# A change to a kernel

A Trainium2 kernel in Tile. Each change is traced through the code before it is run; then its result is given, and at the end why.

## The inputs

From the reference program:

~~~python
D_MODEL = 1024
BATCH = 1
SEQ = 256
DEPTH = 2
DEC_BATCH = 1
DEC_SEQ = 1024
PAST_LEN = 256
GRID_W = 64
EPS = 1e-6
H_A = 8
Q_LORA = 256
KV_LORA = 128
NOPE = 64
ROPE = 32
V_A = 64
D_A = H_A * V_A
ROPE_FREQ = ROPE // 4
ROPE_THETA = 10000.0
Q_BLOCK = 128
H_B = 4
DK_B = 128
DV_B = 128
D_B = H_B * DV_B
CONV_K = 3
CHUNK = 64
D_MIX = D_A + D_B
IN_SIZES = (Q_LORA, KV_LORA, ROPE, D_A, H_B * DK_B, H_B * DK_B, H_B * DV_B, D_B, 2 * H_B, 2 * H_B)
IN_DIM = Q_LORA + KV_LORA + ROPE + D_A + 2 * H_B * DK_B + H_B * DV_B + D_B + 4 * H_B
kernel_name = "hybrid_mla_gdn_diffusion_step"
F32 = jnp.float32
_drawn_inputs = setup_inputs
def setup_inputs(seed: int = 0) -> dict:
    key = jax.random.key(seed)
    ks = jax.random.split(key, 24)
    nrm = lambda k, shape, s: jax.random.normal(k, shape, F32) * s
    dt = jnp.exp(jax.random.uniform(ks[20], (DEPTH, 2, H_B), F32, np.log(1e-3), np.log(1e-1)))
    return {
        "x_prompt": nrm(ks[0], (BATCH, SEQ, D_MODEL), 1.0),
        "x_sample": nrm(ks[1], (DEC_BATCH, DEC_SEQ, D_MODEL), 1.0),
        "cache_ckv": nrm(ks[2], (DEC_BATCH, DEPTH, PAST_LEN, KV_LORA), 1.0),
        "cache_kpe": nrm(ks[3], (DEC_BATCH, DEPTH, PAST_LEN, ROPE), 1.0),
        "state_gdn": nrm(ks[4], (DEC_BATCH, DEPTH, 2, H_B, DK_B, DV_B), 0.1),
        "c": nrm(ks[5], (DEC_BATCH, D_MODEL), 1.0),
        "c_ctx": nrm(ks[6], (D_MODEL,), 1.0),
        "norm_w": 1.0 + nrm(ks[7], (DEPTH, D_MODEL), 0.02),
        "w_ada": nrm(ks[8], (DEPTH, D_MODEL, 3 * D_MODEL), D_MODEL ** -0.5),
        "b_ada": nrm(ks[9], (DEPTH, 3 * D_MODEL), 0.02),
        "w_in": nrm(ks[10], (DEPTH, D_MODEL, IN_DIM), D_MODEL ** -0.5),
        "q_a_norm": 1.0 + nrm(ks[11], (DEPTH, Q_LORA), 0.02),
        "w_qb": nrm(ks[12], (DEPTH, Q_LORA, H_A * (NOPE + ROPE)), Q_LORA ** -0.5),
        "kv_a_norm": 1.0 + nrm(ks[13], (DEPTH, KV_LORA), 0.02),
        "w_kvb": nrm(ks[14], (DEPTH, KV_LORA, H_A * (NOPE + V_A)), KV_LORA ** -0.5),
        "conv_w": nrm(ks[15], (DEPTH, CONV_K, 3 * H_B * DK_B), CONV_K ** -0.5),
        "a_log": jnp.log(jax.random.uniform(ks[16], (DEPTH, 2, H_B), F32, 1.0, 16.0)),
        "dt_bias": dt + jnp.log(-jnp.expm1(-dt)),
        "o_norm": 1.0 + nrm(ks[17], (DEPTH, DV_B), 0.02),
        "w_out": nrm(ks[18], (DEPTH, D_MIX, D_MODEL), D_MIX ** -0.5),
        "final_norm": 1.0 + nrm(ks[19], (D_MODEL,), 0.02),
    }
def setup_inputs(seed=0):
    import zlib
    import numpy as np
    out = dict(_drawn_inputs(seed))
    spreads = {}
    factors = {'cache_ckv': 4.987,
     'cache_kpe': 8.0,
     'q_a_norm': 8.0,
     'o_norm': 6.249,
     'final_norm': 2.829}
    for name, (base, spread) in spreads.items():
        noise = np.random.default_rng([zlib.crc32(name.encode()), seed]).standard_normal(out[name].shape)
        drawn = base * np.exp(spread * noise) if base else spread * noise
        out[name] = __import__('jax').numpy.asarray(drawn.astype(out[name].dtype))
    for name, factor in factors.items():
        out[name] = (out[name] * factor).astype(out[name].dtype)
    return out
~~~

## The kernel

This version passes the check below. Parts that the changes do not touch are left out, as marked.

~~~python
from collections import deque
from contextlib import ExitStack, contextmanager
import numpy as np
import concourse.bass as bass
from concourse import mybir
F32 = mybir.dt.float32
F32R = mybir.dt.float32r
AF = mybir.ActivationFunctionType
ALU = mybir.AluOpType
AX = mybir.AxisListType
PSUM = bass.MemoryType.PSUM
DRAM = bass.MemoryType.DRAM
P = 128
DM = 1024
KD = DM // P
SEQ = 256
NS = 1024
T = SEQ + NS
NT = T // P
PAST = 256
NK = T + PAST
DEPTH = 2
HA = 8
# ... lines 24 to 26 left out
SCALE = 96.0 ** -0.5
BLK = ((0, 256), (256, 512), (768, 512))
TP = T + 2
NEG = -1e30
XB = 6
# ... lines 32 to 43 stand in the diff
    def __init__(self, prio, gen, t):
        self.prio, self.gen, self.t = prio, gen, t
        self.q, self.wait = deque(), None
class Sched:
    CODE = {"PE": 0, "S": 1, "V": 2, "G": 3, "D": 4}
    LAT = (
        {"PE": 0, "S": 197, "V": 196, "G": 200, "D": 200},
        {"PE": 230, "S": 142, "V": 141, "G": 190, "D": 124},
# ... lines 52 to 64 left out
    half = None
# ... lines 66 to 68 left out
        self.flags = set()
        self.t = 0.0
    def add(self, prio, gen):
        Sched.push(lambda: self.th.append(Thread(prio, gen, self.t)))
    def flag(self, name):
        Sched.push(lambda: self.flags.add(name))
# ... lines 75 to 80 left out
    def run(self):
        while self.th:
            best = None
            for t in self.th:
# ... lines 85 to 92 left out
                elif t.wait is None or t.wait in self.flags:
                    r = t.t
                elif t.wait == "bank" and Sched.banks:
                    r = max(t.t, min(Sched.banks))
                else:
                    continue
                if best is None or (r, t.prio) < best[:2]:
                    best = (r, t.prio, t)
            assert best, [(t.gen, t.wait) for t in self.th]
            r, _, t = best
            if t.q:
# ... lines 104 to 110 stand in the diff
            Sched.active = t
            try:
                w = next(t.gen)
# ... lines 114 to 121 left out
    def side(self, prio):
        th, old = Thread(prio, iter(()), self.t), Sched.active
        self.th.append(th)
        Sched.active = th
        yield
        Sched.active = old
    @staticmethod
    def force(op):
        while op in op.thread.q:
# ... lines 131 to 156 left out
    def after(x, eng, slack=0):
# ... lines 158 to 161 left out
    def span(x):
# ... lines 163 to 172 left out
        lo = int(x.offset) % row
        hi = min(lo + sum(a * (b - 1) for a, b in (ap if dram else ap[1:])), row - 1)
        if x.space == PSUM:
            lo, hi = 0, row - 1
# ... lines 177 to 179 left out
class Op:
    def __init__(self, call, eng, ns, outs, ins):
        self.call, self.eng, self.ns = call, eng, ns
        self.outs, self.ins = [Sched.span(x) for x in outs], [Sched.span(x) for x in ins]
        self.thread = Sched.active
        self.half = outs[0].start_partition() if eng == "PE" and int(outs[0].shape[0]) <= 64 else None
# ... lines 186 to 191 left out
    def blocker(self):
        for n, _ in self.outs:
            for y in Sched.pending[n]:
                if y.seq < self.seq and y.thread is not self.thread:
                    return y
        for n, _ in self.ins:
            for y in Sched.pending[n]:
                if y.seq < self.seq and y.thread is not self.thread and n in y.names:
                    return y
    def start(self, slack=0):
        s, g = Sched.clk.get(self.eng, 0.0), self.eng
        for n, sp in self.ins:
# ... lines 204 to 209 left out
        for n, sp in self.outs:
# ... lines 211 to 216 left out
            if isinstance(p, str):
                s = max(s, Sched.after(max(Sched.wr[p]), g, slack), Sched.after(max(Sched.rd[p]), g, slack))
            elif p is not None:
                s = max(s, p)
        return s
    def emit(self):
        s = self.start()
        if self.eng == "PE":
# ... lines 225 to 234 stand in the diff
            Sched.busy.append((s, e))
        if self.eng == "D":
            e = Sched.bw = max(s + 1100, Sched.bw) + self.ns
        Sched.clk[self.eng] = s + self.issue if self.eng == "D" else e
        e = int(e) * 8 + Sched.CODE[self.eng]
        for n, sp in self.ins:
            r = Sched.rd[n]
            for a, b in sp:
                r[a:b] = [max(q, e) for q in r[a:b]]
        for n, sp in self.outs:
# ... lines 245 to 251 left out
class Eng:
    def __init__(self, eng, key):
        self.eng, self.key = eng, key
    def __getattr__(self, name):
        f = getattr(self.eng, name)
        def g(*a, **k):
            aps = [x for x in list(a[1:]) + list(k.values()) if hasattr(x, "start_partition")]
            acc = k.get("accum_out")
# ... lines 260 to 281 left out
    def ns(self, name, a, k, aps):
# ... lines 283 to 312 left out
        self.pool, self.bufs, self.t0 = pool, bufs, Sched.clk.get("PE", 0.0)
    def tile(self, shape, dtype, tag=None, name=None, bufs=None):
        k = dict(name=name)
        p = self.t0
        if tag is not None:
            k["tag"] = tag
            h = Sched.hist.setdefault((id(self), tag), [])
            b = bufs or self.bufs
            if len(h) >= b:
                p = h[-b]
                while Sched.pending.get(p):
                    Sched.force(Sched.pending[p][0])
        if bufs is not None:
            k["bufs"] = bufs
        t = self.pool.tile(shape, dtype, **k)
        Sched.span(t)
        Sched.pred[t.name] = p
        if tag is not None:
            h.append(t.name)
        return t
def body(tc, I, O):
# ... lines 334 to 338 left out
    Sched.banks, Sched.active, Sched.bw = [0.0] * 7, None, 0.0
    Sched.busy.clear()
    def open_pool(stack, name, bufs=1, **k):
        return Pool(stack.enter_context(tc.tile_pool(name=name, bufs=bufs, **k)), bufs)
    PE, V, S, G, SY = Eng(nc.tensor, "PE"), Eng(nc.vector, "V"), Eng(nc.scalar, "S"), Eng(nc.gpsimd, "G"), Eng(nc.sync, "D")
    GD = Eng(nc.gpsimd, "D")
    cp = open_pool(ctx, "cp")
    dp = open_pool(ctx, "dp", space=DRAM)
    pp = open_pool(ctx, "pp", bufs=7, space=PSUM)
    sp = open_pool(ctx, "sp", space=PSUM)
    def bank(name):
        yield "bank"
        Sched.banks.remove(min(Sched.banks))
        t = pp.pool.tile([P, 512], F32, tag="mm", name=name)
        Sched.span(t)
        return t
    def free(t):
        Sched.push(lambda: Sched.banks.append(Sched.after(max(Sched.wr[t.name] + Sched.rd[t.name]), "PE")))
# ... lines 357 to 364 left out
    Sched.spin = lambda: nc.tensor.matmul(spare, ident, ident, start=True, stop=True)
    twos = cp.tile([P, 64], F32, name="twos")
# ... lines 367 to 383 left out
    def late_const():
        for t, nm in ((cwl, "convw"), (tri, "tri"), (maskd, "maskd")):
            SY.dma_start(t, I[nm])
        SY.dma_start(adt.rearrange("p a b c -> p (a b c)"), I["adt"].to_broadcast([P, DEPTH * 16]))
    def late_math():
        V.tensor_scalar(cwh.rearrange("p a b c -> p (a b c)"), cwl.rearrange("p a b c -> p (a b c)"), 0.5, None, op0=ALU.mult)
        S.activation(neg_ea, adt[:, :, 0, :], AF.Exp)
        V.tensor_scalar(neg_ea, neg_ea, -1.0, None, op0=ALU.mult)
        V.tensor_scalar(onw, vecs[:, :, 11:12], 0.5, None, op0=ALU.mult)
    xs = dp.tile([T, DM], F32, name="xs")
    gates_d = dp.tile([8, P, T], F32, name="gates_d")
# ... lines 395 to 401 stand in the diff
    def rsqrt_act(out, in_, scale=1.0, bias=0.0):
        S.activation(out, in_, AF.Ln, scale=scale, bias=bias)
        S.activation(out, out, AF.Exp, scale=-0.5)
    def ada(l, s, half, load, msb):
        c0 = s * DM + half * 512
        pt = None
        for k in range(KD):
            w = yield from load(l, k, c0)
# ... lines 410 to 418 left out
        pt = yield from bank("modtp")
# ... lines 420 to 446 left out
    def emit_h(l, t, x, hh, hl, pool, s2):
# ... lines 448 to 452 left out
        V.tensor_scalar(xn, x, rs, None, op0=ALU.mult)
        yield 0
        for k0 in (0, 4):
            pt = yield from bank("htp")
            pv = pt.rearrange("p (a b) -> p a b", a=4)
# ... lines 458 to 472 left out
    hp = open_pool(ctx, "hp", side="right")
# ... lines 474 to 478 left out
    def mixer(l, hhl):
        sd = Sched()
# ... lines 481 to 489 left out
        thg = lambda: wp.tile([P, 512], F32, tag="thg", name="thg", bufs=2)
# ... lines 491 to 541 left out
            def loads():
                for t in range(2):
                    yield from load_x(t)
                yield from load_w(0, 0)
                yield from load_w(0, 1)
                for t in range(2, XB):
                    yield from load_x(t)
                late_const()
                for t in range(XB, NT):
                    yield from load_x(t)
                yield from load_w(1, 0)
                yield from load_w(1, 1)
            def ada_init():
                n = 0
                def get(l, k, c0):
                    nonlocal n
                    if k:
                        sd.flag(f"wu{n-1}")
                    yield f"lw{n}"
                    n += 1
                    return wq[n - 1]
# ... lines 563 to 611 left out
        def load_thread(names):
# ... lines 613 to 615 left out
            for i0 in range(0, len(tl), 2):
                raws = []
                for qi, half in tl[i0 : i0 + 2]:
                    M = 80 if names[qi] == "misc" else P
# ... lines 620 to 622 left out
                for i, raw in enumerate(raws, i0):
                    qi, half = tl[i]
                    M = 80 if names[qi] == "misc" else P
# ... lines 626 to 679 left out
            rc = wp.tile([P, 2, 4], F32, tag="rc", name="rc", bufs=2)
# ... lines 681 to 736 left out
        def ada_thread():
# ... lines 738 to 742 left out
            def loads():
                for ll, s, half in jobs:
                    for k in range(KD):
                        i = len(wq)
                        if i >= 2:
                            yield f"au{i-2}"
                        w = wp.tile([P, 512], F32, tag="wa", name="wa", bufs=2)
                        c0 = s * DM + half * 512
                        SY.dma_start(w, I["w_ada"][ll, k * P : (k + 1) * P, c0 : c0 + 512])
                        wq.append(w)
                        sd.flag(f"al{i}")
                        yield 0
            def get(l, k, c0):
                nonlocal n
                if n:
                    sd.flag(f"au{n-1}")
                yield f"al{n}"
                n += 1
                return wq[n - 1]
# ... lines 762 to 765 left out
        def w_thread():
            order = ORDER.split()
            need = {'q0': 'misc2', 'lk': 'latq', 'k2': 'latk'}
# ... lines 769 to 771 left out
            acc = {}
# ... lines 773 to 776 left out
            for qi, (cur, bl) in enumerate(steps):
                if l and not qi:
                    continue
                if l == 0 and qi == 0:
                    todo = [(0, (0,)), (1, (0,)), (0, (1,))]
                elif l == 0 and qi == 1:
                    todo = [(1, (1,))]
                else:
                    todo = [(qi, (0, 1))]
                for qj, halves in todo:
                    cur, bl = steps[qj]
                    if cur in need:
                        yield need[cur]
                    M = 80 if cur == "misc" else P
                    for b in bl:
                        c0, n = BLK[b]
                        for half in halves:
# ... lines 794 to 799 left out
                            hi, lo = wtiles[qj, half]
# ... lines 801 to 804 left out
                            if b == bl[-1]:
                                sd.flag(f"rel{qj}.{half}")
                        if half:
                            evq.append((cur, b, c0, n, ps))
                            sd.flag(f"ev{len(evq)-1}")
                if qi == len(steps) - TAIL - 1:
                    sd.add(PR['oa'], open_attn())
            yield 0
# ... lines 813 to 818 stand in the diff
        def s_thread():
            yield "gdn"
            yield "misc"
# ... lines 822 to 825 left out
            SY.dma_start(tab, I["tab"])
# ... lines 827 to 883 left out
            pv = pl[:, 0:80].rearrange("p (a b) -> p a b", a=2)
# ... lines 885 to 907 left out
        hd = {}
# ... lines 909 to 947 left out
            bp = ap.tile([P, 2, NT], F32, tag="bp", name="bp", bufs=2)
# ... lines 949 to 1068 left out
            q2 = ap.tile([P, NT], F32, tag="q2", name="q2", bufs=4)
# ... lines 1070 to 1082 left out
        def g_thread(h):
# ... lines 1084 to 1127 left out
            for n in range(8):
# ... lines 1129 to 1176 left out
                for ci, d, c, samp, last in act:
                    bk = yield from bank("po")
                    po = b4(bk)
# ... lines 1180 to 1184 left out
                for ci, d, c, samp, last in act:
                    po, bk = pos[ci]
# ... lines 1187 to 1205 left out
            for c0 in range(0, T, 256):
                pt = yield from bank("otp")
                gt = ap.tile([P, 256], F32, tag="kpt", name="gt", bufs=2)
                SY.dma_start(gt, gates_d[4 + h, :, c0 : c0 + 256])
                for i in range(2):
                    PE.transpose(pt[:, i * P : (i + 1) * P], oT[:, c0 // P + i, :], ident)
                V.scalar_tensor_tensor(gt, in0=pt[:, :256], scalar=onw[:, l], in1=gt, op0=ALU.mult, op1=ALU.mult)
# ... lines 1213 to 1225 stand in the diff
            S.copy(hi[64:96, T:NK], pt[0:32, :PAST])
            V.tensor_tensor(lo[64:96, T:NK], pt[0:32, :PAST], hi[64:96, T:NK].bitcast(F32), op=ALU.subtract)
            free(pt)
            S.copy(hi[64:96, 0:T], x.bitcast(F32))
# ... lines 1230 to 1258 stand in the diff
                PE.transpose(pt[:, c * P : (c + 1) * P], cc[:, c, :], ident)
# ... lines 1260 to 1265 stand in the diff
            ws.close()
# ... lines 1267 to 1285 stand in the diff
            for c in "kqv":
                yield f"{c}{HB-1}"
            cs_, sn = [wp.tile([P, T], F32, tag="z", name="rt", bufs=2)[:, 0:NS] for _ in range(2)]
            SY.dma_start(cs_, I["tabq"][0])
            SY.dma_start(sn, I["tabq"][1])
            for g in range(2):
                w = wp.tile([P, 514], F32, tag="thc", name="wpe", bufs=1)[:, 0:512].rearrange("p (a b) -> p a b", a=2)
                SY.dma_start(w, I["w_qpe"][l, g])
                yield 0
                for b, (c0, n) in enumerate(BLK):
                    pts = []
                    for i in range(1 if b == 0 else 2):
                        pt = yield from bank("rp")
                        for k in range(2):
                            PE.matmul(pt[:, :n], w[:, k, i * P : (i + 1) * P], qn[:, k, c0 : c0 + n], start=(k == 0), stop=(k == 1))
                        pts.append(pt)
                        yield 0
                    A = wp.tile([P, 514], F32, tag="yc", name="ra", bufs=2)[:, :n]
                    if b == 0:
                        S.copy(A, pts[0][:, :n])
                    else:
                        B = wp.tile([P, 514], F32, tag="yc", name="rb_", bufs=2)[:, :n]
                        V.tensor_tensor(A, pts[0][:, :n], cs_[:, c0 - SEQ : c0 - SEQ + n], op=ALU.mult)
                        V.tensor_tensor(B, pts[1][:, :n], sn[:, c0 - SEQ : c0 - SEQ + n], op=ALU.mult)
# ... lines 1310 to 1322 stand in the diff
                for c in range(4):
                    PE.matmul(pt[:, c * P : (c + 1) * P], ckv[:, (c0 + c) * P : (c0 + c + 1) * P], wv[:, p * P : (p + 1) * P])
                yield 0
                S.copy(vv[:, c0 : c0 + 4, :], pt.rearrange("p (a b) -> p a b", a=4))
# ... lines 1327 to 1377 stand in the diff
                    yield f"pm{i-PMB}"
                pt = yield from bank("pm")
                for r in range(reps):
                    PE.matmul(pt[:, r * 256 : r * 256 + xn], hi[0:96, (t + r) * P : (t + r + 1) * P], kh[0:96, x0 : x0 + xn])
                with sd.side(PR["red" if h else "red0"]):
                    if reps == 1:
                        V.tensor_reduce(out, pt[:, 0:xn], axis=AX.X, op=ALU.max)
                    else:
                        V.tensor_reduce(out, pt.rearrange("p (a b) -> p a b", a=2), axis=AX.X, op=ALU.max)
                    free(pt)
# ... lines 1388 to 1408 stand in the diff
            PE.transpose(pt[0:NT, 0:P], mx, ident)
            yield 0
            mt = at["mt"]
            S.mul(mt, pt[0:NT, 0:P], -1.0)
            free(pt)
            md = dp.tile([1, T], F32, name=f"mx_d{l}_{h}")
# ... lines 1415 to 1494 stand in the diff
            sd.flag(f"ga{h}.{c0}")
            nfin.append(c0)
            if nfin.count(c0) == HA:
# ... lines 1498 to 1503 stand in the diff
            cx = open_pool(xs_, f"cx{l}", bufs=1)
            yield 0
            for e in range(8):
                hi = cw.tile([P, DM], F32R, tag=f"woh{e}", name=f"woh{e}")
                lo = cw.tile([P, DM], F32R, tag=f"wol{e}", name=f"wol{e}")
                wo.append((hi, lo))
                for hf in range(2):
                    raw = cx.tile([P, 512], F32, tag="wor", name="wor", bufs=8)
                    sl = slice(hf * 512, hf * 512 + 512)
# ... lines 1513 to 1529 left out
        def split_wo(w, e):
            hi, lo, raw = w
            S.copy(hi, raw)
            (V if len(wor) % 2 < VWO else G).tensor_tensor(lo, raw, hi.bitcast(F32), op=ALU.subtract)
        def open_c():
# ... lines 1535 to 1538 left out
            if l == DEPTH - 1:
                cc_["fn"] = hp.tile([P, DM], F32, tag="hh0", name="fn")
                SY.dma_start(cc_["fn"], I["final_norm"].to_broadcast([P, DM]))
            load_gate(2, pc)
            sd.flag("C")
            if l < DEPTH - 1:
                sd.add(6, next_w())
        def load_c():
            for t in range(NT):
                if t == 1:
# ... lines 1549 to 1555 stand in the diff
                    yield "tm0"
                    yield "C"
                if t >= 3:
                    yield f"fin{t-3}"
                if t != 1:
                    x = cc_[0 if t % 3 == 0 else 1].tile([P, DM], F32, tag="x", name="x", bufs=1 if t % 3 == 0 else 2)
                SY.dma_start(x, (I["x"] if l == 0 else xs)[t * P : (t + 1) * P, :])
# ... lines 1563 to 1566 left out
                    of = pool.tile([P, 8, P], F32, tag="of", name="of")
# ... lines 1568 to 1583 left out
        def fin(t):
# ... lines 1585 to 1596 left out
            else:
# ... lines 1598 to 1601 left out
                for hf in range(2):
                    sl = slice(hf * 512, hf * 512 + 512)
# ... lines 1604 to 1606 left out
        def mm_thread():
            for t in range(NT):
# ... lines 1609 to 1615 left out
                for hf in range(2):
                    pt = yield from bank("wop")
                    cs = slice(hf * 512, hf * 512 + 512)
# ... lines 1619 to 1627 left out
                        tm = cc_[0].tile([P, 512], F32, tag="of", name="tm0")
# ... lines 1629 to 1638 left out
        def next_w():
            yield "ld8"
            raw = cc_[0].tile([P, KD, 80], F32, tag="of", name="nraw")
            SY.dma_start(raw, I["w_misc"][l + 1])
            yield "mm8"
            hi, lo = [cc_[0].tile([P, KD, 80], F32R, tag=f"o{i}", name=f"nw{i}") for i in "hl"]
# ... lines 1645 to 1655 left out
        cs, ps_ = ExitStack(), ExitStack()
# ... lines 1657 to 1688 left out
def layout(inp):
    A = {k: np.asarray(v) for k, v in inp.items()}
    f = np.float32
    R = {}
# ... lines 1693 to 1695 left out
    tiles = [w[:, :, i * P : (i + 1) * P] for i in range(3)]
# ... lines 1697 to 1700 left out
    for nm in ("ga", "gb"):
        for i in range(4):
            tiles.append(w[:, :, off[nm] + i * P : off[nm] + (i + 1) * P])
    R["w_main"] = np.stack([t.reshape(DEPTH, KD, P, P).transpose(0, 2, 1, 3) for t in tiles], axis=1)
    kp = w[:, :, 384:416]
    misc = np.concatenate([kp, kp[:, :, sw], w[:, :, 2976:2992]], axis=2)
    R["w_misc"] = misc.reshape(DEPTH, KD, P, 80).transpose(0, 2, 1, 3)
    wq = A["w_qb"].reshape(DEPTH, 2, P, HA, 96)
    pe = wq[..., 64:].reshape(DEPTH, 2, P, 2, 4, 32)
# ... lines 1710 to 1716 stand in the diff
    R["convw"] = cw.transpose(4, 0, 3, 2, 1).reshape(P, DEPTH, 12, 3)
    col = lambda v, n: v.reshape(DEPTH, n, P).transpose(2, 0, 1)
    R["vecs"] = np.concatenate([col(A["norm_w"], 8), col(A["q_a_norm"], 2), col(A["kv_a_norm"], 1), col(A["o_norm"], 1)], axis=2)
    R["bada"] = A["b_ada"].reshape(DEPTH, 3, KD, P).transpose(3, 0, 1, 2)
    R["cvec"] = np.stack([A["c_ctx"].reshape(KD, P).T, A["c"][0].reshape(KD, P).T], axis=1)
    R["adt"] = np.stack([A["a_log"].reshape(DEPTH, 8), A["dt_bias"].reshape(DEPTH, 8)], axis=1).reshape(1, -1)
    R["final_norm"] = A["final_norm"].reshape(1, DM)
    for k in ("cache_ckv", "cache_kpe", "state_gdn", "w_ada", "w_out"):
        R[k] = A[k]
# ... lines 1726 to 1751 left out
~~~

## The check

Each version is built for the chip and then run in the instruction-level simulator with its race detector on. The run must end, and the outputs must be finite and agree with the reference within bounds. A version can fail by a data race, a semaphore race, a deadlock, NaN or inf, wrong values, a read of memory that it has not written, or a refusal by the build. The simulator fills memory that was never written with NaN and refuses most reads of bytes that still belong to an earlier tile. Tile gives a tile its slot at its first write; tiles of one tag take their slots in the order in which the code first writes them, while other ready work may be reordered; a deadlock over slots is found when the kernel is built. The race detector takes semaphore waits and drains, with what follows from them, as order. Queue order serves between TensorE's matmuls and transposes, except in the row-tile case below; on another engine it does not order a compute instruction's write after an earlier compute instruction's read, whatever the distance. It also counts as data races, when nothing orders them, two engines on one PSUM bank and 32-partition quadrant, reads included; two matmuls from different row tiles of one tiling mode into one bank and quadrant; and two Pool instructions in which different Q7 cores both read or both write the same 16 partitions, the cores being counted from each operand's start partition. A wait on an engine's compute instruction covers its earlier compute instructions. Most reads of SBUF or PSUM bytes last written under another tensor's name are refused, padding included.

## Change 1, to the kernel above

~~~diff
--- before.py
+++ after.py
@@ -32,12 +32,12 @@
 WB = 8
 TAIL = 6
 ORDER = 'misc k0 q0 k1 q1 v0 l0 l1 gb0 lk ga0 k2 q2 v1 k3 q3 v2 v3 gb1 gb2 gb3 ga1 ga2 ga3'
-PR = dict(ada=2.2, w=2.5, e=2.4, load=2.3, s=1, g=2, p=2.1, kp=2.2, q2=2.2, lat=1, oa=2.45, rope=2.44, prep0=3, prep=3, vv=3, main=4, fin=2, ex=4, red=3, red0=3, prec=5, ldc=4.5, mm=5, fc=1)
-VADD = (3, 7, 11)
+PR = dict(ada=2.2, w=2.5, e=2.4, load=2.3, s=1, g=2, p=2.1, kp=2.2, q2=2.2, lat=1, oa=2.45, rope=2.44, proj=2.445, prep0=3, prep=3, vv=3, main=4, fin=2, ex=4, la=2, red=3, red0=3, prec=5, ldc=4.5, mm=5, fc=1)
+VADD = (6,)
 VLAST = 1
 VWO = 0
 PMB = 2
-PACE = (0, 0, 0, 1, 2, 3, 4, 4, 5, 6, 7)
+PVB = 2
 def coff(c):
     return c * P + (2 if c >= 2 else 0)
 class Thread:
@@ -104,7 +104,7 @@
                 if isinstance(t.q[0], Op):
                     self.t = t.t = max(t.t, t.q[0].start())
                 Sched.step(t)
-                while t.q and isinstance(t.q[0], Op) and t.q[0].half and not t.q[0].blocker():
+                while t.q and isinstance(t.q[0], Op) and t.q[0].half is not None and not t.q[0].blocker():
                     Sched.step(t)
                 continue
             t.t, t.wait = r, None
@@ -225,10 +225,13 @@
             n = self.outs[0][0]
             if (self.half is None) != (Sched.half is None):
                 s = max(s, Sched.clk.get("PE", 0.0) + (92 if Sched.half is None else 200))
-            if self.half is not None:
-                if Sched.half not in (None, (n, self.half)) and Sched.half[0] == n:
-                    self.ns = 8
-            Sched.half = None if self.half is None else (n, self.half)
+            if self.half is None:
+                Sched.half = None
+            elif Sched.half and Sched.half[0] == n and self.half not in Sched.half[1]:
+                self.ns = 8
+                Sched.half[1].add(self.half)
+            else:
+                Sched.half = (n, {self.half})
         e = s + self.ns
         if self.eng == "PE":
             Sched.keep_warm(s)
@@ -395,7 +398,9 @@
     qn_d = dp.tile([P, 2, T], F32, name="qn_d")
     ckv_d = dp.tile([P, T], F32, name="ckv_d")
     kpe_d = dp.tile([32, T], F32, name="kpe_d")
-    qpe_d = dp.tile([2, P, T], F32, name="qpe_d")
+    qpe_d = dp.tile([2, P, 2, T], F32, name="qpe_d")
+    kx_d = dp.tile([HA // 2, P, 2, NK], F32, name="kx_d")
+    qx_d = dp.tile([HA // 2, P, 2, T], F32, name="qx_d")
     o_d = dp.tile([8, P, T], F32, name="o_d")
     gate_d = dp.tile([DEPTH, 2, DM], F32, name="gate_d")
     wz_d = [dp.tile([2, NT, P * P + P], F32, name=f"wz_d{i}") for i in range(2)]
@@ -813,6 +818,7 @@
             sd.flag("W")
             yield "evac"
             yield "rope1"
+            yield "proj"
             if l == 0:
                 yield "ada"
             open_rest()
@@ -1213,13 +1219,14 @@
                 free(pt)
                 SY.dma_start(o_d[4 + h, :, c0 : c0 + 256], gt)
             sd.flag(f"done{h}")
-        Kt, Q, vvt, at = [], [], {}, {}
+        Kt, Qh, Ql, vvt, at = [], [], [], {}, {}
         def pe_rows(s):
             hi, lo = Kt[s]
             x = lo[64:96, 0:T]
             SY.dma_start(x.bitcast(F32), kpe_d)
-            ck = bp.tile([P, 2, 32], F32, tag="pe", name="ck", bufs=3) if s else at["ck"]
-            SY.dma_start(ck, I["cache_kpe"][0, l].rearrange("(c p) f -> p c f", p=P))
+            ck = bp.tile([P, 2, 32], F32, tag="pe", name="ck", bufs=4) if s else at["ck"]
+            if s:
+                SY.dma_start(ck, I["cache_kpe"][0, l].rearrange("(c p) f -> p c f", p=P))
             pt = yield from bank("ckt")
             for c in range(2):
                 PE.transpose(pt[0:32, c * P : (c + 1) * P], ck[:, c, :], ident)
@@ -1230,29 +1237,58 @@
             G.tensor_tensor(x, x.bitcast(F32), hi[64:96, 0:T].bitcast(F32), op=ALU.subtract)
             G.memset(hi[96:97, :].bitcast(F32), 1.0)
             G.memset(lo[96:97, :].bitcast(F32), 0.0)
-            G.memset(Q[s][1][96:97, :].bitcast(F32), 0.0)
-            yield 0
+            G.memset(Ql[s][96:97, :].bitcast(F32), 0.0)
+            yield 0
+        def split(x, n):
+            i = at["evn"] = at.get("evn", -1) + 1
+            ev = at["ev"][i % 2]
+            S.copy(ev[:, 0, :n], x)
+            (V if x.space == PSUM else G).tensor_tensor(ev[:, 1, :n], x, ev[:, 0, :n].bitcast(F32), op=ALU.subtract)
+            return ev[:, :, :n].bitcast(F32)
+        def proj():
+            ckv, qn = at["ckv"], at["qn"]
+            for p in range(HA // 2):
+                hw = at["hw"][p % 2]
+                for k0 in range(0, NK, 512):
+                    pt = yield from bank("kp")
+                    PE.matmul(pt, hw[:, 2, :], ckv[:, k0 : k0 + 512])
+                    yield 0
+                    SY.dma_start(kx_d[p, :, :, k0 : k0 + 512], split(pt, 512))
+                    free(pt)
+                for c0, n in BLK:
+                    pt = yield from bank("qp")
+                    for k in range(2):
+                        PE.matmul(pt[:, :n], hw[:, k, :], qn[:, k, c0 : c0 + n], start=(k == 0), stop=(k == 1))
+                    yield 0
+                    SY.dma_start(qx_d[p, :, :, c0 : c0 + n], split(pt[:, :n], n))
+                    free(pt)
+                if p + 2 < HA // 2:
+                    SY.dma_start(hw, I["w_hd"][l, p + 2])
+                yield 0
+                sd.flag(f"proj{p}")
+            sd.flag("proj")
         def open_attn():
             t1 = hp.tile([P, 4096], F32, tag="hh1", name="at1")
             t2 = hp.tile([P, 4096], F32R, tag="hl1", name="at2")
             t3 = hp.tile([P, 2048], F32R, tag="hh0", name="at3")
             t4 = hp.tile([P, 2048], F32, tag="hl0", name="at4")
             ckv, qn = t1[:, 0:NK], t1[:, NK:].rearrange("p (a b) -> p a b", a=2)
-            o = T + 256
-            small = t4[:, T:o]
-            at.update(ckv=ckv, qn=qn, qr=t4[:, 0:T], hw=[t4[:, o + 192 * i : o + 192 * i + 192].rearrange("p (a b) -> p a b", a=3) for i in range(2)])
+            small, hw = t4[:, 0:256], t4[:, 1280:2048]
+            at.update(ckv=ckv, qn=qn, t1=t1, t4=t4, hw=[hw[:, 384 * i : 384 * i + 384].rearrange("p (a b) -> p a b", a=3) for i in range(2)])
+            at["ev"] = [t4[:, 256:1280].bitcast(F32R).rearrange("p (a b) -> p a b", a=2), ap.tile([P, 2, 512], F32R, tag="ev", name="ev", bufs=1)]
             at["mx"] = [small[:, 10 * i : 10 * i + 10] for i in range(2)]
             at["mp"] = [small[:, 32 + 24 * i : 56 + 24 * i].rearrange("p (a b) -> p a b", a=8) for i in range(2)]
             at["mt"] = small[0:NT, 128:256]
             Kt.append((t2[:, 0:NK], t3[:, 0:NK]))
-            Q.append((t2[:, NK : NK + T], t2[:, NK + T : NK + 2 * T]))
+            Qh.append(t2[:, NK : NK + T])
+            Ql.append(t2[:, NK + T : NK + 2 * T])
+            for i in range(2):
+                SY.dma_start(at["hw"][i], I["w_hd"][l, i])
             SY.dma_start(ckv[:, 0:T], ckv_d)
             SY.dma_start(qn, qn_d)
-            o += 192
-            cc = t4[:, o : o + 256].rearrange("p (a b) -> p a b", a=2)
-            at["ck"] = t4[:, o + 256 : o + 320].rearrange("p (a b) -> p a b", a=2)
+            cc, at["ck"] = [t4[:, a:b].rearrange("p (a b) -> p a b", a=2) for a, b in ((256, 512), (512, 576))]
             SY.dma_start(cc, I["cache_ckv"][0, l].rearrange("(c p) f -> p c f", p=P))
-            sd.add(PR["rope"], rope())
+            SY.dma_start(at["ck"], I["cache_kpe"][0, l].rearrange("(c p) f -> p c f", p=P))
             yield 0
             pt = yield from bank("cct")
             for c in range(2):
@@ -1260,6 +1296,9 @@
             V.tensor_copy(ckv[:, T:NK], pt[:, :PAST])
             free(pt)
             yield from pe_rows(0)
+            sd.add(PR["rope"], rope())
+            sd.add(PR['proj'], proj())
+            sd.add(PR['prep0'], loads(0))
             sd.add(PR['prep0'], prep(0))
         def open_rest():
             nonlocal bp
@@ -1267,19 +1306,23 @@
             bp = open_pool(bs, f"b{l}", bufs=1, side="right")
             t5 = hp.tile([P, 4096], F32R, tag="hh2", name="at5")
             t6 = hp.tile([P, 4096], F32R, tag="hl2", name="at6")
-            f6 = t6[:, NK:].bitcast(F32)
+            f6, t1, t4 = t6[:, NK:].bitcast(F32), at["t1"], at["t4"]
             at["ga"] = [f6[:, 0:640], f6[:, 640:1280]]
-            at["ob"] = [bp.tile([P, 512], F32, tag=f"ob{i}", name=f"ob{i}") for i in range(2)]
-            wv = at["wv"] = bp.tile([P, 512], F32, tag="wv", name="wv")
-            SY.dma_start(wv, I["w_v"][l])
+            at["ob"] = [t4[:, 256:768], t4[:, 768:1280]]
+            at["rc"] = [t1[:, 3072:3584], t1[:, 3584:4096]]
+            at["pe0"] = t4[:, 1280:1536].rearrange("p (a b) -> p a b", a=2)
+            at["wv"] = t4[:, 1536:2048]
+            SY.dma_start(at["wv"], I["w_v"][l])
             Kt.append((t5[:, 0:NK], t6[:, 0:NK]))
-            Q.append((t5[:, NK : NK + T], t5[:, NK + T : NK + 2 * T]))
+            Qh.extend([t5[:, NK : NK + T], t6[:, NK + T : NK + 2 * T]])
+            Ql.append(t5[:, NK + T : NK + 2 * T])
             for h in range(HA):
                 if h:
+                    sd.add(PR['prep'], loads(h))
                     sd.add(PR['prep'], prep(h))
                 if h % 2 == 0:
                     sd.add(PR['vv'], vproj(h // 2))
-                sd.add(PR['main'], main(h))
+            sd.add(PR['main'], main())
             sd.add(PR['prec'], pre_c())
         def rope():
             qn = at["qn"]
@@ -1310,13 +1353,13 @@
                         G.tensor_tensor(A, A, B, op=ALU.add)
                     for pt in pts:
                         free(pt)
-                    SY.dma_start(qpe_d[g, :, c0 : c0 + n], A)
+                    SY.dma_start(qpe_d[g, :, :, c0 : c0 + n], split(A, n))
                     yield 0
                 sd.flag(f"rope{g}")
         def vproj(p):
             ckv, wv = at["ckv"], at["wv"]
             if p:
-                yield f"prep{2*p}"
+                yield f"main{2*p-2}"
             vv = vvt[p] = bp.tile([P, NK // P, P], F32, tag="vv", name="vv", bufs=2)
             for c0 in (0, 4, 8):
                 pt = yield from bank("vp")
@@ -1327,51 +1370,34 @@
                 free(pt)
             yield 0
             sd.flag(f"vv{p}")
+        def loads(h):
+            s, p, g = h % 2, h // 2, h // 4
+            rows, pe = slice(64 * s, 64 * s + 64), slice(32 * (h % 4), 32 * (h % 4) + 32)
+            kh, kl, qh, ql = *Kt[s], Qh[h % 3], Ql[s]
+            if h >= 3:
+                yield f"main{h-3}"
+            yield f"rope{g}"
+            SY.dma_start(qh[64:96].bitcast(F32), qpe_d[g, pe, 0])
+            yield f"proj{p}"
+            SY.dma_start(qh[0:64].bitcast(F32), qx_d[p, rows, 0])
+            for i, (a, b, after) in enumerate(((0, 256, "m{}.0"), (256, 768, "m{}.4"), (768, 1280, "m{}.8"), (1280, NK, "main{}"))):
+                if h >= 2:
+                    yield after.format(h - 2)
+                SY.dma_start(kh[0:64, a:b].bitcast(F32), kx_d[p, rows, 0, a:b])
+                sd.flag(f"kk{h}.{i}")
+            SY.dma_start(ql[64:96].bitcast(F32), qpe_d[g, pe, 1])
+            SY.dma_start(ql[0:64].bitcast(F32), qx_d[p, rows, 1])
+            SY.dma_start(kl[0:64].bitcast(F32), kx_d[p, rows, 1])
+            yield 0
+            sd.flag(f"hd{h}")
         def prep(h):
             s = h % 2
-            ckv, qn = at["ckv"], at["qn"]
             if h:
                 yield f"prep{h-1}"
-            if h >= 2:
-                yield f"main{h-2}"
             if h == 1:
                 yield from pe_rows(1)
-            hw = at["hw"][s]
-            SY.dma_start(hw, I["w_hd"][l, h])
-            yield f"rope{h//4}"
-            SY.dma_start(at["qr"][64:96, :], qpe_d[h // 4, 32 * (h % 4) : 32 * (h % 4) + 32, :])
-            kh, kl = Kt[s]
-            for k0 in (0, 768):
-                pt = yield from bank("kp")
-                for j in range(2):
-                    PE.matmul(pt[64 * j : 64 * j + 64, :384], hw[:, 2, :], ckv[:, k0 + 384 * j : k0 + 384 * j + 384])
-                yield 0
-                for j in range(2):
-                    S.copy(kh[0:64, k0 + 384 * j : k0 + 384 * j + 384], pt[64 * j : 64 * j + 64, :384])
-                for j in range(2):
-                    sl = slice(k0 + 384 * j, k0 + 384 * j + 384)
-                    V.tensor_tensor(kl[0:64, sl], pt[64 * j : 64 * j + 64, :384], kh[0:64, sl].bitcast(F32), op=ALU.subtract)
-                free(pt)
-                yield 0
-            hi, lo = Q[s]
+            kh, hi = Kt[s][0], Qh[h % 3]
             mx, mp = at["mx"][s], at["mp"][s]
-            def qproj(bl):
-                pt = yield from bank("qp")
-                for j, b in enumerate(bl):
-                    c0, n = BLK[b]
-                    for k in range(2):
-                        PE.matmul(pt[64 * j : 64 * j + 64, :n], hw[:, k, :], qn[:, k, c0 : c0 + n], start=(k == 0), stop=(k == 1))
-                yield 0
-                for j, b in enumerate(bl):
-                    c0, n = BLK[b]
-                    S.copy(at["qr"][0:64, c0 : c0 + n], pt[64 * j : 64 * j + 64, :n])
-                free(pt)
-                for b in bl:
-                    c0, n = BLK[b]
-                    q = at["qr"][0:96, c0 : c0 + n]
-                    S.copy(hi[0:96, c0 : c0 + n], q)
-                    G.tensor_tensor(lo[0:96, c0 : c0 + n], q, hi[0:96, c0 : c0 + n].bitcast(F32), op=ALU.subtract)
-                yield 0
             def mxp(t, x0, xn, out, reps=1):
                 i = at["pm"] = at.get("pm", -1) + 1
                 if i >= PMB:
@@ -1388,21 +1414,18 @@
                     sd.flag(f"pm{i}")
                 yield 0
             def pace(i):
-                if h:
-                    yield f"m{h-1}.{PACE[i]}"
+                yield f"kk{h}.{i}"
+                if h >= 2:
+                    yield ("m{0}.1", "m{0}.6", "m{1}.0", "m{1}.2")[i].format(h - 2, h - 1)
             yield from pace(0)
-            yield from qproj((0,))
             yield from mxp(0, 0, 256, mx[:, 0:2], 2)
-            for b in (1, 2):
-                if b == 1:
-                    yield from pace(1)
-                    yield from qproj((1, 2))
-                for t in range(4 * b - 2, 4 * b + 2, 2):
-                    for q in (t, t + 1):
-                        yield from pace(5 * b - 3 + q - (4 * b - 2))
-                        for i, x0 in enumerate((256, 768)):
-                            yield from mxp(q, x0, 512, mp[:, q - 2, i : i + 1])
-                    yield from mxp(t, 1280, 256, mp[:, t - 2 : t, 2], 2)
+            for i, x0 in enumerate((256, 768)):
+                yield from pace(i + 1)
+                for q in range(2, NT):
+                    yield from mxp(q, x0, 512, mp[:, q - 2, i : i + 1])
+            yield from pace(3)
+            for t in range(2, NT, 2):
+                yield from mxp(t, 1280, 256, mp[:, t - 2 : t, 2], 2)
             V.tensor_reduce(mx[:, 2:NT], mp, axis=AX.X, op=ALU.max)
             yield 0
             pt = yield from bank("mxt")
@@ -1415,80 +1438,106 @@
             SY.dma_start(md.rearrange("o (t f) -> (o t) f", f=P), mt)
             SY.dma_start(hi[96:97, :].bitcast(F32), md)
             yield 0
+            yield f"hd{h}"
             sd.flag(f"prep{h}")
-        def main(h):
-            s, p, e = h % 2, h // 2, h % 2
-            if h:
-                yield f"main{h-1}"
-            if h >= 2:
-                yield f"ga{h-2}.0"
-                yield f"ga{h-2}.{SEQ}"
-            yield f"prep{h}"
-            yield f"vv{p}"
-            (kh, kl), (qh, ql) = Kt[s], Q[s]
-            vv = vvt[p]
-            ga = at["ga"][s]
-            rows = slice(64 * e, 64 * e + 64)
-            for x in range(2):
-                SY.dma_start(ga[64 * x : 64 * x + 64, 0:P], gates_d[p, rows, x * P : (x + 1) * P])
-                SY.dma_start(ga[64 * x : 64 * x + 64, P:640], gates_d[p, rows, SEQ + x * 512 : SEQ + (x + 1) * 512])
-            for kts, c0, n, g0 in ((range(0, 2), 0, P, 0), (range(2, NK // P), SEQ, 512, P)):
-                po = yield from bank("po")
-                def pv(kt, pe):
-                    for x in range(2):
-                        PE.matmul(po[64 * x : 64 * x + 64, :n], vv[:, kt, rows], pe[:, x, :n], start=(kt == kts[0]), stop=(kt == kts[-1]))
-                prev = acc = None
-                for kt in kts:
-                    if kts[0]:
-                        sd.flag(f"m{h}.{kt-2}")
-                    if acc is None:
-                        pe = acc = bp.tile([P, 2, 512], F32, tag="pe0", name="pe0", bufs=2)
-                    else:
-                        pe = bp.tile([P, 2, 512], F32, tag="pe", name="pe", bufs=3)
-                    for x in range(2):
-                        if n < 512 and x:
-                            continue
-                        w = 2 * n if n < 512 else n
-                        sp = yield from bank("sp")
-                        cs = slice(c0 + x * n, c0 + x * n + w)
-                        for i, (a, q) in enumerate(((kh, qh), (kh, ql), (kl, qh))):
-                            PE.matmul(sp[:, :w], a[0:97, kt * P : (kt + 1) * P], q[0:97, cs], start=(i == 0), stop=(i == 2))
-                        with sd.side(PR["ex"]):
-                            if n < 512:
-                                S.activation(pe[:, :, :n], sp[:, :w].rearrange("p (a b) -> p a b", a=2), AF.Exp, scale=SCALE)
-                            else:
-                                S.activation(pe[:, x, :], sp, AF.Exp, scale=SCALE)
-                            free(sp)
-                        yield 0
-                    if prev:
-                        pv(*prev)
-                        if prev[0] > kts[0]:
+        def main():
+            todo, done = [], []
+            def pv(n):
+                sums = [b for b in done if b["age"]]
+                for b in list(done):
+                    b["age"] += 1
+                    if b in sums:
+                        done.remove(b)
+                for x in todo[:n]:
+                    b, kt = x["b"], x["kt"]
+                    yield f"vv{b['h']//2}"
+                    if kt == b["kts"][0]:
+                        b["po"] = yield from bank("po")
+                for b in sums:
+                    b["pd"] = yield from bank("pd")
+                for x in todo[:n]:
+                    b, kt, m = x["b"], x["kt"], x["b"]["n"]
+                    for y in range(2):
+                        PE.matmul(b["po"][64 * y : 64 * y + 64, :m], vvt[b["h"] // 2][:, kt, b["rows"]], x["pe"][:, y, :m], start=(kt == b["kts"][0]), stop=(kt == b["kts"][-1]))
+                for b in sums:
+                    for y in range(2):
+                        PE.matmul(b["pd"][64 * y : 64 * y + 64, : b["n"]], twos, b["acc"][:, y, :])
+                yield 0
+                for b in sums:
+                    sd.add(PR["fin"], finish(b))
+                for x in todo[:n]:
+                    b, kt, m = x["b"], x["kt"], x["b"]["n"]
+                    if kt > b["kts"][0]:
+                        last = kt == b["kts"][-1]
+                        with sd.side(PR["la" if last else "ex"]):
+                            (V if last and VLAST or kt in VADD else G).tensor_tensor(b["acc"], b["acc"], x["pe"][:, :, :m], op=ALU.add)
+                        if last:
+                            done.append(b)
+                del todo[:n]
+            for h in range(HA):
+                s, p, e = h % 2, h // 2, h % 2
+                need = [f"prep{h}"] + ([f"ga{h-2}.0", f"ga{h-2}.{SEQ}"] if h >= 2 else [])
+                if todo and not sd.flags.issuperset(need):
+                    yield from pv(len(todo))
+                    yield 0
+                for x in need:
+                    yield x
+                kh, kl, qh, ql = *Kt[s], Qh[h % 3], Ql[s]
+                ga = at["ga"][s]
+                rows = slice(64 * e, 64 * e + 64)
+                for x in range(2):
+                    SY.dma_start(ga[64 * x : 64 * x + 64, 0:P], gates_d[p, rows, x * P : (x + 1) * P])
+                    SY.dma_start(ga[64 * x : 64 * x + 64, P:640], gates_d[p, rows, SEQ + x * 512 : SEQ + (x + 1) * 512])
+                for kts, c0, n, g0 in ((range(0, 2), 0, P, 0), (range(2, NK // P), SEQ, 512, P)):
+                    blk = dict(age=0, h=h, kts=kts, c0=c0, n=n, rows=rows, ga=ga[:, g0 : g0 + n])
+                    for kt in kts:
+                        if kts[0]:
+                            sd.flag(f"m{h}.{kt-2}")
+                        if kt == kts[0]:
+                            pe = bp.tile([P, 2, 512], F32, tag="pe0", name="pe0", bufs=2) if kt else at["pe0"]
+                            blk["acc"] = pe[:, :, :n]
+                        else:
+                            pe = bp.tile([P, 2, 512], F32, tag="pe", name="pe", bufs=4)
+                        for x in range(2):
+                            if n < 512 and x:
+                                continue
+                            w = 2 * n if n < 512 else n
+                            sp = yield from bank("sp")
+                            cs = slice(c0 + x * n, c0 + x * n + w)
+                            for i, (a, q) in enumerate(((kh, qh), (kh, ql), (kl, qh))):
+                                PE.matmul(sp[:, :w], a[0:97, kt * P : (kt + 1) * P], q[0:97, cs], start=(i == 0), stop=(i == 2))
                             with sd.side(PR["ex"]):
-                                (V if kt in VADD else G).tensor_tensor(acc[:, :, :n], acc[:, :, :n], prev[1][:, :, :n], op=ALU.add)
-                        yield 0
-                    prev = (kt, pe)
-                pv(*prev)
-                (V if VLAST else G).tensor_tensor(acc[:, :, :n], acc[:, :, :n], prev[1][:, :, :n], op=ALU.add)
-                sd.add(PR['fin'], finish(h, po, acc, n // P, c0, n, ga[:, g0 : g0 + n]))
-                yield 0
-            sd.flag(f"main{h}")
-        def finish(h, po, acc, m, c0, n, ga):
+                                if n < 512:
+                                    S.activation(pe[:, :, :n], sp[:, :w].rearrange("p (a b) -> p a b", a=2), AF.Exp, scale=SCALE)
+                                else:
+                                    S.activation(pe[:, x, :], sp, AF.Exp, scale=SCALE)
+                                free(sp)
+                            yield 0
+                        todo.append(dict(b=blk, kt=kt, pe=pe))
+                        if len(todo) > PVB:
+                            yield from pv(PVB)
+                            yield 0
+                sd.flag(f"main{h}")
+            while todo or done:
+                yield from pv(len(todo))
+                yield 0
+        def finish(b):
+            h, c0, n, ga, po, pd = (b[q] for q in ("h", "c0", "n", "ga", "po", "pd"))
             p, e = h // 2, h % 2
             i = at["n"] = at.get("n", -1) + 1
             if i >= 2:
                 yield f"ob{i-2}"
-            pd = yield from bank("pd")
-            for x in range(2):
-                PE.matmul(pd[64 * x : 64 * x + 64, :n], twos, acc[:, x, :n])
-            yield 0
-            ob = at["ob"][i % 2]
-            V.reciprocal(ob[:, :n], pd[:, :n])
+            ob, rc = at["ob"][i % 2], at["rc"][i % 2]
+            V.tensor_tensor(ob[:, :n], po[:, :n], ga, op=ALU.mult)
+            free(po)
+            S.copy(rc[:, :n], pd[:, :n])
             free(pd)
             yield 0
-            G.tensor_tensor(ob[:, :n], ga, ob[:, :n], op=ALU.mult)
-            yield 0
-            V.tensor_tensor(ob[:, :n], po[:, :n], ob[:, :n], op=ALU.mult)
-            free(po)
+            for x in range(0, n, P):
+                V.reciprocal(rc[:, x : x + P], rc[:, x : x + P])
+                yield 0
+            G.tensor_tensor(ob[:, :n], ob[:, :n], rc[:, :n], op=ALU.mult)
+            yield 0
             for x in range(2):
                 SY.dma_start(o_d[p, 64 * e : 64 * e + 64, c0 + x * n : c0 + (x + 1) * n], ob[64 * x : 64 * x + 64, :n])
             sd.flag(f"ob{i}")
@@ -1498,6 +1547,8 @@
                 sd.flag(f"attn{c0}")
         def pre_c():
             yield f"done{HB-1}"
+            yield "proj"
+            yield "rope1"
             gs.close()
             cw = open_pool(cs, f"cw{l}", bufs=1)
             xs_ = ExitStack()
@@ -1549,7 +1600,7 @@
                     yield f"main{HA-2}"
                     yield f"vv{HA//2-1}"
                     yield f"prep{HA-1}"
-                    m1 = hp.tile([P, 4, DM], F32, tag="hh1", name="m1")
+                    m1 = at["t1"].rearrange("p (a b) -> p a b", a=4)
                     n1 = hp.tile([P, 2, 8, P], F32R, tag="hl1", name="n1")
                     x, of, cc_["tm"] = m1[:, 0], m1[:, 1].rearrange("p (a b) -> p a b", a=8), m1[:, 2]
                 elif t == 2:
@@ -1710,7 +1761,8 @@
     pe = np.concatenate([pe.reshape(DEPTH, 2, P, 2, P), pe[..., sw].reshape(DEPTH, 2, P, 2, P)], axis=-1)
     R["w_qpe"] = pe.transpose(0, 3, 2, 1, 4)
     wkv = A["w_kvb"].reshape(DEPTH, P, HA, 128)
-    R["w_hd"] = np.concatenate([wq[..., :64].transpose(0, 3, 2, 1, 4), wkv[..., :64].transpose(0, 2, 1, 3)[:, :, :, None]], axis=3)
+    hd = np.concatenate([wq[..., :64].transpose(0, 3, 2, 1, 4), wkv[..., :64].transpose(0, 2, 1, 3)[:, :, :, None]], axis=3)
+    R["w_hd"] = hd.reshape(DEPTH, HA // 2, 2, P, 3, 64).transpose(0, 1, 3, 4, 2, 5).reshape(DEPTH, HA // 2, P, 3, P)
     R["w_v"] = wkv[..., 64:].reshape(DEPTH, P, 512)
     cw = A["conv_w"].reshape(DEPTH, 3, 3, HB, P)
     cw = cw[:, :, [1, 0, 2]]
~~~

### Trace

1. Hunks in order.
 - Constants: `PR` gains `proj` and `la`; `VADD=(6,)`; `PACE` goes; `PVB = 2`.
 - `Sched.run` and `emit`: `half` 0 now counts as a half; `Sched.half` holds a set.
 - DRAM: `qpe_d` [2,P,2,T], new `kx_d` [4,P,2,NK], `qx_d` [4,P,2,T].
 - The thread that calls `open_rest` also waits for `"proj"`.
 - `pe_rows`: `ck` tag `pe` bufs 4; `Q` becomes `Qh` and `Ql`.
 - New `split` and `proj`. `open_attn` recuts `t4`; new `ap` tile `ev`.
 - `open_rest`: `ob`, `pe0`, `wv` in `t4`, `rc` in `t1`, a third `Qh` in `t6`.
 - `rope` writes the split pair; `vproj` waits `main{2p-2}`; new `loads(h)`; shorter `prep`.
 - `main` becomes one thread with `todo` and `done`; `finish(b)` gets `po` and `pd`.
 - `pre_c` waits `proj` and `rope1`; `m1` becomes a view of `t1`; `w_hd` is packed by head pairs.

2. `w_hd`. `hd` is (2,8,128,3,64); reshape (2,4,2,128,3,64), transpose (0,1,3,4,2,5) gives (2,4,128,3,2,64), then (2,4,128,3,128). Even heads take columns 0-63, odd heads 64-127. `loads` reads `rows = slice(64*s, 64*s+64)`, which agrees.

3. `t4` is 2048 wide: `small` 0:256, `ev[0]` 256:1280 (2x512), `hw` 1280:2048 (two of 384 = 3x128). `cc` 256:512 and `ck` 512:576 lie under `ev[0]`. Can a split land there before `cc` and `ck` are read? `sd.add(PR["rope"], rope())` and `proj` come after `yield from pe_rows(0)`, so both transposes have been traced earlier, and `blocker` holds a write behind any pending earlier op on the same name. Closed.

4. Later overlays: `ob` 256:1280 over `ev[0]`, `pe0` 1280:1536 and `wv` 1536:2048 over `hw`, `rc` at `t1` 3072:4096 over `qn`. The last users of `ev`, `hw` and `qn` are `rope` and `proj`; the opener yields `"rope1"` and `"proj"` before `open_rest()`. All are views of the same tile, so no read meets bytes under another name. `pe0` is written by the Exp before the PE reads it. `ckv` (0:1536) is untouched by `rc`.

5. `t6`: `f6` starts at 1536, `ga` occupies 1536:2816, the third `Qh` 2816:4096. Disjoint and exactly full.

6. `split`: the subtract goes to VectorE when `x.space == PSUM`, else to GpSimd, so GpSimd never gets a PSUM operand, which the Trainium skill's PSUM page forbids. VectorE takes one PSUM and one SBUF input, both from partition 0. The reloaded hi parts were rounded by `S.copy` into F32R before the store, so the DMA returns the same bits. `ev` alternates by `evn` between two threads; the name blockers keep each pair's store before its overwrite.

7. `loads(0)`: waits `rope0`, fills `qh[64:96]`, waits `proj0`, fills `qh[0:64]`, then `kk0.0` to `kk0.3`. `prep(0)` reads `hi[0:96]` and `kh[0:96]` only after `kk0.i`; rows 64:96 of `kh` came from `pe_rows(0)`. Row 96 of `hi` comes from `md`, row 96 of `lo` from the memset. `hd0` precedes `prep0`, so `main` sees `kl` and `ql`.

8. `loads(2)`: `Kt[0]` still serves head 0. Columns 0:256 (kt 0,1) wait `m0.0`, set at kt 2; 256:768 (kt 2-5) wait `m0.4`, set at kt 6; 768:1280 wait `m0.8`, set at kt 10; the rest, `kl` and `ql` wait `main0`. `qh` is `Qh[2]`, new. `loads(3)` reuses `Qh[0]` after `main0`. No flag above `m.9` is asked for. For the last, h=7: `Qh[1]` after `main4`, `Kt[1]` after pieces of head 5. Right.

9. Can the flags make a cycle? `prep(2)` needs `m0.1`, `m0.6`, `m1.0`, `m1.2`, and `main0` through `kk2.3`. Head 1 runs up to `m1.9` needing only `prep1`. `loads(2)` needs nothing of head 2. `vproj(1)` needs `main0`; the first PV of head 2 needs `vv1`. No cycle.

10. `main`, head 0: kt 0, 1, 2 make `todo` 3, so `pv(2)` consumes 0 and 1, leaving [2]; block 0 enters `done` with age 0. kt 4 triggers pv(2,3): age becomes 1. kt 6 triggers pv(4,5): block 0 is in `sums`, `pd` is taken, two `twos` matmuls, `finish`. kt 10 gives pv(8,9); [10,11] remain. Head 1 kt 0 gives pv(10,11). At the end `while todo or done` drains, with `pv(0)` aging the last block.

11. Slots: at a `pe` allocation `todo` holds at most two, so the tile four back has had its PV and add traced; bufs 4 suffice, `ck` included. `pe0` bufs 2 serves alternate heads; head h+2 comes long after the denominator matmuls. The fixed `at["pe0"]` is rewritten at the next head's kt 0, after block 0 was summed at pv(4,5). The `vv` of heads 0,1 is replaced by `vproj(2)` after `main2`, and head 1's last PV was traced at head 2 kt 0.

12. The accumulator: `acc` is the first `pe` itself. Its PV matmuls are traced before the first add, and the side-thread adds are ordered by `blocker` on outputs. `b in sums` compares dicts, which differ at `h` or `kts` before any view is compared.

13. PSUM: `po` halves go to partitions 0-63 and 64-127, K = 128 both times: column tiles in separate quadrants, not row tiles. `start` clears only the written quadrants, and `pd` is another bank. Seven banks: `main` holds at most two `po` and the `pd`s; `finish` frees them and needs no bank itself, while `mxp` frees its own through a side thread. No hold-and-wait ring appears.

14. `ga{h-2}` flags are awaited before `ga` is reloaded. Block 1 of head h-2 gets its `finish` during head h-1 (pv(2,3)), so the wait can be met; the stall branch drains `todo` first.

15. `m1` as a view of `t1`: it uses 0:1024, 1024:2048 and 2048:3072, while `rc` stays in 3072:4096. `ckv` is dead after `vv3`, which is awaited. A new tile of tag `hh1` would have needed all `rc` uses released; the view avoids that.

16. Does a later tile of tag `hl0` come before the last `ob` use in `t4`? The writer in phase C is in left-out lines. `ob` formerly lived in `bp`, whose closing already had to follow `finish`; nothing printed takes `hl0` earlier. `n1` over `t2` waits `main6`, the last user of `t2`.

17. Space: `bp` loses 6 KiB (`ob0`, `ob1`, `wv`) and gains 4 KiB (a fourth `pe`); `ap` gains 4 KiB for `ev`. The total cannot be formed. `gs.close()` follows `proj` and `rope1`, so if `gs` owns `ap`, `ev` is dead by then.

18. Weighing: no printed line yields a fault. The riskiest new access is the early overwrite of `kh` by pieces under a running head, closed by `yield after.format(h - 2)`. The residual doubts are the unseen `hl0` writer and the 4 KiB in `ap`. The forecast is a pass.

Verdict before the run: it passes the check (chance of passing: 70 in 100).

### Result

The version passed the check. It also gave the right result on a Trainium2 chip.

## Why change 1 passed

A near version deadlocked:

~~~text
DeadlockException: Deadlock detected!
Tile m1_10611 (needed by I-10613, InstDMACopy from kernel.py::264) is waiting for a slot of tag 'hh1' of pool 'hp' (bufs=1); all of that tag's slots are held by at1_6487.
If the tiles on a line above must be live at the same time, raise bufs= for their tag or give some of them another tag.
  line 1798, in kernel: with tile.TileContext(nc) as tc:
~~~

From that version to this one (the hunks that bear on the fault; 3 others are left out):

~~~diff
--- before.py
+++ after.py
@@ -1274,5 +1275,5 @@
             ckv, qn = t1[:, 0:NK], t1[:, NK:].rearrange("p (a b) -> p a b", a=2)
             small, hw = t4[:, 0:256], t4[:, 1280:2048]
-            at.update(ckv=ckv, qn=qn, hw=[hw[:, 384 * i : 384 * i + 384].rearrange("p (a b) -> p a b", a=3) for i in range(2)])
+            at.update(ckv=ckv, qn=qn, t1=t1, t4=t4, hw=[hw[:, 384 * i : 384 * i + 384].rearrange("p (a b) -> p a b", a=3) for i in range(2)])
             at["ev"] = [t4[:, 256:1280].bitcast(F32R).rearrange("p (a b) -> p a b", a=2), ap.tile([P, 2, 512], F32R, tag="ev", name="ev", bufs=1)]
             at["mx"] = [small[:, 10 * i : 10 * i + 10] for i in range(2)]
@@ -1306,10 +1307,11 @@
             t5 = hp.tile([P, 4096], F32R, tag="hh2", name="at5")
             t6 = hp.tile([P, 4096], F32R, tag="hl2", name="at6")
-            f6, qn = t6[:, NK:].bitcast(F32), at["qn"].rearrange("p a b -> p (a b)")
+            f6, t1, t4 = t6[:, NK:].bitcast(F32), at["t1"], at["t4"]
             at["ga"] = [f6[:, 0:640], f6[:, 640:1280]]
-            at["ob"], at["rc"] = [[qn[:, x + 512 * i : x + 512 * i + 512] for i in range(2)] for x in (0, 1024)]
-            at["pe0"] = qn[:, 2048:2304].rearrange("p (a b) -> p a b", a=2)
-            wv = at["wv"] = bp.tile([P, 512], F32, tag="wv", name="wv")
-            SY.dma_start(wv, I["w_v"][l])
+            at["ob"] = [t4[:, 256:768], t4[:, 768:1280]]
+            at["rc"] = [t1[:, 3072:3584], t1[:, 3584:4096]]
+            at["pe0"] = t4[:, 1280:1536].rearrange("p (a b) -> p a b", a=2)
+            at["wv"] = t4[:, 1536:2048]
+            SY.dma_start(at["wv"], I["w_v"][l])
             Kt.append((t5[:, 0:NK], t6[:, 0:NK]))
             Qh.extend([t5[:, NK : NK + T], t6[:, NK + T : NK + 2 * T]])
@@ -1599,5 +1601,5 @@
                     yield f"vv{HA//2-1}"
                     yield f"prep{HA-1}"
-                    m1 = hp.tile([P, 4, DM], F32, tag="hh1", name="m1")
+                    m1 = at["t1"].rearrange("p (a b) -> p a b", a=4)
                     n1 = hp.tile([P, 2, 8, P], F32R, tag="hl1", name="n1")
                     x, of, cc_["tm"] = m1[:, 0], m1[:, 1].rearrange("p (a b) -> p a b", a=8), m1[:, 2]
~~~

The easiest place to break was the phase C buffer `m1`. `load_c` builds it after `main6`, `vv3` and `prep7`, while head 7's `main` and `finish` may still be ahead. In the near version `m1` was a new tile of tag `hh1`, yet `ob`, `rc` and `pe0` were views of `qn`, which lies in `at1`, that tag's holder with `bufs=1`. The message says `m1` waits for a slot held by `at1`: a tag's slot passes on only when its holder's uses are done. None of the three waits covers head 7's uses of `ob` and `rc`, so these can come later in the code. Likely `finish`'s stores stand behind `m1`'s load on the sync queue; the message names the tiles and the load, not the other half of the cycle.

Here `m1 = at["t1"].rearrange("p (a b) -> p a b", a=4)` asks for no slot. Ordinary dependencies on bytes remain, and the ranges are apart: the printed uses of `m1` are columns 0 to 3071, `rc` is 3072 to 4095. `ob` and `pe0` moved to `t4`; in the near layout `ob` covered 1536 to 2559 of `t1`, inside those `m1` slices. `ckv` (0 to 1535) is dead after `vv3`, `qn` after `rope` and `proj`.

The trace in hindsight. The forecast was right. Step 15 decided it: it says a new `hh1` tile "would have needed all `rc` uses released; the view avoids that", which is what the near version's message shows. Its last step nevertheless ranked the early overwrite of `kh` as the riskiest access. One count is false: step 13 says `main` holds at most two `po`. When a later head runs pv(2,3), the bank for its block 1 is taken while the previous head's block 1 still awaits its `finish` and its own block 0 is in `done`, so three `po` and one `pd` are held. That is four of seven banks, and the step's conclusion stands. Steps 16 and 17 rested on left-out lines: the unseen next writer of `hl0`, the closing of `bp`, which stack owns `ap`, and the space total. The pass settles that the build accepts the space and finds no slot deadlock, including over `hl0`.

To carry over. When late scratch is cut from a tile of a one-slot tag, check whether the next tile of that tag is first written before the scratch's last use in code; if it becomes a view instead, check that the column ranges used at the same time are disjoint.
